# A change to a kernel

A Trainium2 kernel in raw Bass. Each change is traced through the code before it is run; then its result is given, and at the end why.

## The inputs

From the reference program:

~~~python
D_MODEL = 1024
BATCH = 1
SEQ = 256
DEPTH = 2
D_MIX = D_MODEL
SB_HEAD_DIM = 64
SB_HEADS = (D_MIX // 2) // SB_HEAD_DIM
SB_WIDTH = SB_HEADS * SB_HEAD_DIM
SB_BLOCK = 128
GLA_HEADS = 4
GLA_DV = (D_MIX // 2) // GLA_HEADS
GLA_DK = GLA_DV // 2
GLA_K_WIDTH = GLA_HEADS * GLA_DK
GLA_V_WIDTH = GLA_HEADS * GLA_DV
GLA_RANK = 16
GLA_GATE_NORM = 16.0
GLA_CHUNK = 64
D_IN_PROJ = 3 * SB_WIDTH + 2 * GLA_K_WIDTH + 2 * GLA_V_WIDTH + GLA_RANK
N_GROUPS = 4
EXPERTS_PER_GROUP = 8
TOP_K_IN_GROUP = 2
D_EXPERT = 256
N_MOD = 6
EPS = 1e-6
GRID_W = 64
ROPE_THETA = 10000.0
NEG_INF = -1e30
Q_BLOCK = 128
MLA_HEADS = 4
MLA_Q_RANK = 192
MLA_KV_RANK = 128
MLA_NOPE_DIM = 64
MLA_ROPE_DIM = 32
MLA_V_DIM = 64
DIFF_HEADS = 4
DIFF_QK_DIM = 32
DIFF_V_DIM = 64
SWA_Q_HEADS = 4
SWA_KV_HEADS = 2
SWA_GROUP = SWA_Q_HEADS // SWA_KV_HEADS
SWA_HEAD_DIM = 64
WINDOW = 128
SWA_BLOCK = 128
NA_HEADS = 4
NA_HEAD_DIM = 64
NA_ROWS_MAX = 8
NA_COLS = 16
D_FF = 4 * D_MODEL
def setup_inputs(seed=0):
    out = dict(first_inputs(seed))
    for name, value in second_inputs(seed + 1).items():
        if name != "x":
            out[name + "_2"] = value
    return out
def setup_inputs(seed=0):
    import zlib
    import numpy as np
    out = dict(_drawn_inputs(seed))
    spreads = {}
    factors = {'norm_mix': 2.989,
     'b_gk': 2.969,
     'q_gain': 8.0,
     'k_gain': 5.098,
     'gla_gain': 5.491,
     'b_router_grp': 24.198,
     'b_router_exp': 17.467,
     'mla_q_norm_g_2': 13.916,
     'diff_lambda_k1_2': 2.923,
     'diff_lambda_q2_2': 4.029,
     'diff_lambda_k2_2': 8.0,
     'diff_subln_g_2': 8.728,
     'swa_sinks_2': 8.0,
     'norm_ffn': 5.751,
     'mla_kv_norm_g_2': 3.412,
     'na_rpb_2': 4.207,
     'out_g_mla_2': 6.679,
     'out_g_swa_2': 5.666,
     'out_g_na_2': 6.193,
     'norm2_g_2': 3.384}
    for name, (base, spread) in spreads.items():
        noise = np.random.default_rng([zlib.crc32(name.encode()), seed]).standard_normal(out[name].shape)
        drawn = base * np.exp(spread * noise) if base else spread * noise
        out[name] = __import__('jax').numpy.asarray(drawn.astype(out[name].dtype))
    for name, factor in factors.items():
        out[name] = (out[name] * factor).astype(out[name].dtype)
    return out
~~~

## The kernel

This version passes the check below. Parts that the changes do not touch are left out, as marked.

~~~python
import math
from contextlib import ExitStack
import numpy as np
import concourse.bass as bass
from concourse import mybir
F32 = mybir.dt.float32
F32R = mybir.dt.float32r
U32 = mybir.dt.uint32
ALU = mybir.AluOpType
ACT = mybir.ActivationFunctionType
AX = mybir.AxisListType
EPS = 1e-6
NEG = -1e30
RING = 4
SPLIT = 3
CH = 2048
ORDER = {"mix1": "2201210121101234012341234211234123412341234123412341234123412341234",
         "mix2": "0132301201230123021301230130212301230121031302323021310013022213101301232023012302031213"}
def layout(parts):
    at, n = {}, 0
    for name, w in parts:
        at[name] = (n, w)
        n += w
    return at, n
CONSTS = [("ident", 128), ("tri", 128), ("neg1", 128), ("mneg", 128), ("keep", 128), ("glam", 128),
          ("swa", 512), ("nam", 64), ("cos32", 32), ("sin32", 32), ("cos64", 64), ("sin64", 64),
          ("reset", 256), ("iota8", 8), ("ones", 128), ("stri", 128), ("slot", 128)]
PARAMS = [("c", 8)]
# ... lines 29 to 34 left out
C_AT, C_N = layout(CONSTS)
P_AT, P_N = layout(PARAMS)
class Eng:
    def __init__(self, sem):
        self.sem, self.n, self.items = sem, 0, []
    def op(self, fn, *waits, inc=True, chain=True):
        w = [t for t in waits if t is not None]
        if chain and self.n:
            w.append((self.sem, self.n))
        if inc:
            self.n += 1
        self.items.append((w, fn, self.sem if inc else None, 1))
        return (self.sem, self.n)
    def dma(self, fn, sem, value, *waits):
        self.items.append(([t for t in waits if t is not None], fn, sem, 16))
        return (sem, value)
    def begin(self, sem):
        self.outer = (self.items, self.n, self.sem)
        self.items, self.n, self.sem = [], 0, sem
    def end(self, flag, wait, at=None):
        body = self.items
        self.items, self.n, self.sem = self.outer
        item = ("if", flag, wait, body)
        if at is None:
            self.items.append(item)
        else:
            self.items[at] = item
    def now(self):
        return (self.sem, self.n) if self.n else None
    def replay(self, eng, items=None):
        seen = {}
        for waits, fn, sem, by in self.items if items is None else items:
            if waits == "if":
                flag, wait, body = fn, sem, by
                eng.wait_ge(*wait)
                seen[wait[0]] = max(seen.get(wait[0], 0), wait[1])
                with eng.If(eng.value_load(flag, min_val=0, max_val=1) > 0):
                    self.replay(eng, body)
# ... lines 73 to 83 left out
def program(nc, a, out, plan):
    ctx = ExitStack()
    with ctx:
        base = (nc.sbuf_base + 63) // 64 * 64
        top = [base]
        ctx.enter_context(nc.sbuf_tensor("fence", [128, (nc.sbuf_usable_end - base) // 4 - 32], F32))
        def sb(name, shape, dt=F32, at=None):
            if at is None:
                at = top[0]
                top[0] += (int(np.prod(shape[1:])) * 4 + 31) // 32 * 32
                assert top[0] <= nc.sbuf_usable_end
            return nc.alloc_sbuf_tensor_at(name, shape, dt, offset=at)
        def sem(name):
            return ctx.enter_context(nc.semaphore(name))
# ... lines 98 to 103 left out
        sw = sb("sw", [128, SPLIT * 2 * CH], at=top[0] - SPLIT * 2 * CH * 4)
# ... lines 105 to 115 left out
        U_N = 9216
        A_N = (nc.sbuf_usable_end - top[0]) // 128 * 32
# ... lines 118 to 120 left out
        ps = ctx.enter_context(nc.psum_tensor("ps", [128, 8, 512], F32))
        PE, DV, AC, PO, SP = (Eng(sem(f"e_{n}")) for n in ("pe", "dve", "act", "pool", "sp"))
        ENG = (PE, DV, AC, PO)
        def C(name):
            o, w = C_AT[name]
            return cst[:, o:o + w]
        def PR(name, rows=128):
            o, w = P_AT[name]
            return prm[0:rows, o:o + w]
        ident = C("ident")
        def carve(off, *dims, of=ar):
            n = int(np.prod(dims))
            assert off + n <= of.shape[1], (off, n, of.shape)
            v = of[:, off:off + n]
            if len(dims) == 2:
                return v.rearrange("p (a b) -> p a b", b=dims[1])
            if len(dims) == 3:
                return v.rearrange("p (a b c) -> p a b c", b=dims[1], c=dims[2])
            if len(dims) == 4:
                return v.rearrange("p (a b c d) -> p a b c d", b=dims[1], c=dims[2], d=dims[3])
            return v
        def bc(ap, axis, n):
            v = ap.unsqueeze(axis)
            shape = list(v.shape)
            shape[axis] = n
            return v.to_broadcast(shape)
        def V(name, *args, w=(), **kw):
            return DV.op(lambda e: getter(e, name)(*args, **kw), *w)
        table = {}
        def getter(e, name):
            return table[name](e)
        table.update({
            "copy": lambda e: e.tensor_copy, "tt": lambda e: e.tensor_tensor, "ts": lambda e: e.tensor_scalar,
# ... lines 154 to 157 left out
        def G(name, *args, w=(), **kw):
            return PO.op(lambda e: getter(e, name)(*args, **kw), *w)
        def A(out_, in_, func, w=(), **kw):
            return AC.op(lambda e: e.activation(out_, in_, func, **kw), *w)
        def acopy(out_, in_, w=()):
            return AC.op(lambda e: e.activation(out_, in_, ACT.Copy), *w)
        def mm(out_, pairs, w=()):
            t, n = None, len(pairs)
            for i, (l, r) in enumerate(pairs):
                t = PE.op(lambda e, l=l, r=r, i=i: e.matmul(out_, l, r, start=(i == 0), stop=(i == n - 1)),
                          *(w if i == 0 else ()), inc=(i == n - 1), chain=False)
            return t
        def mm1(out_, l, r, start, stop, w=(), inc=False):
            return PE.op(lambda e: e.matmul(out_, l, r, start=start, stop=stop, skip_group_check=True), *w,
                         inc=inc, chain=False)
        def parts3(l, r):
            return [(l[0], r[0]), (l[0], r[1]), (l[1], r[0])]
        def tr(out_, in_, w=(), inc=True):
            k = in_.shape[0]
            return PE.op(lambda e: e.transpose(out_, in_, ident[0:k, 0:k]), *w, inc=inc, chain=False)
        class Banks:
            def __init__(self, lo=0, hi=8):
                self.lo, self.hi, self.at, self.freed = lo, hi, lo, [[] for _ in range(8)]
            def get(self, n=1):
                if self.at + n > self.hi:
                    self.at = self.lo
                b = self.at
                self.at += n
                w = [t for i in range(b, b + n) for t in self.freed[i]]
                for i in range(b, b + n):
                    self.freed[i] = None
                return b, w
            def put(self, b, n, *tokens):
                for i in range(b, b + n):
                    self.freed[i] = [t for t in tokens if t is not None]
        pb = Banks()
        class Stream:
            def __init__(self):
                self.sems = [sem(f"w{i}") for i in range(RING)]
                self.plan, self.raw_free, self.toks, self.tiles = [], [], [], []
                self.at = self.ready = 0
                self.hold = True
                self.spl_free, self.n_spl, self.spl_of = [()] * SPLIT, 0, {}
            def add(self, src, *dims, parts=128, split=True):
                n, slot = len(self.plan), len(self.plan) % RING
                size = int(np.prod(dims))
                tile = ring[0:parts, slot, 0:size]
                self.plan.append((tile, dims, split, parts, size))
                self.raw_free.append(None)
                v = tile.rearrange("p (a b) -> p a b", b=dims[1]) if len(dims) == 2 else tile
                waits = [lambda: self.raw_free[n - RING]] if n >= RING else []
                self.toks.append(SP.dma(lambda e: e.dma_start(v, src), self.sems[slot], 16 * (n // RING + 1), *waits))
            def prepare(self):
                while self.ready < len(self.plan) and self.ready < self.at + SPLIT:
                    n = self.ready
                    tile, dims, split, parts, size = self.plan[n]
                    def shaped(v):
                        return v.rearrange("p (a b) -> p a b", b=dims[1]) if len(dims) == 2 else v
                    if split:
                        if self.hold:
                            return
                        s = self.n_spl % SPLIT
                        if self.spl_free[s] is None:
                            return
                        self.n_spl += 1
                        self.spl_of[n] = s
                        hi, lo = spl[0:parts, s, 0, 0:size], spl[0:parts, s, 1, 0:size]
                        t = AC.op(lambda e, hi=hi, tile=tile: e.activation(hi, tile, ACT.Copy), self.toks[n], *self.spl_free[s], chain=False)
                        t = DV.op(lambda e, hi=hi, lo=lo, tile=tile: e.tensor_tensor(lo, tile, hi, ALU.subtract), t, chain=False)
                        self.spl_free[s] = None
                        self.raw_free[n] = t
                        self.tiles.append(((shaped(hi), shaped(lo)), t))
                    else:
                        self.tiles.append((shaped(tile), self.toks[n]))
                    self.ready += 1
            def release(self):
                self.hold = False
                self.prepare()
            def next(self):
                n = self.at
                self.at += 1
                self.prepare()
                return (*self.tiles[n], n)
            def free(self, n, tok):
                if n in self.spl_of:
                    self.spl_free[self.spl_of[n]] = (tok,)
                else:
                    self.raw_free[n] = tok
                self.prepare()
        W = Stream()
        def barrier():
            toks = [e.now() for e in ENG]
            for e in ENG:
                e.items.append(([t for t in toks if t is not None], None, None, 0))
            pb.freed = [[] for _ in range(8)]
            pb.at = 0
        def merge(gens, order=""):
            live = dict(enumerate(gens))
            def step(q):
                try:
                    next(live[q])
                except StopIteration:
                    del live[q]
# ... lines 261 to 266 left out
        def lanes(order, *gens):
            toks = [PE.now(), AC.now(), DV.now(), PO.now()]
            for e in ENG:
                e.items.append((toks, None, None, 0))
            W.hold = True
            merge(gens, order)
            barrier()
            W.release()
        s_ld = sem("s_ld")
        n_ld = 0
        def load(dst, src, *waits):
            nonlocal n_ld
            n_ld += 16
            SP.dma(lambda e: e.dma_start(dst, src), s_ld, n_ld, *waits)
# ... lines 281 to 283 left out
        LD = (s_ld, n_ld)
# ... lines 285 to 288 left out
        def rstd(dst, ss, dim, w=()):
            n = dst.shape[-1]
            G("ts", dst, ss, 1.0 / dim, EPS, ALU.mult, ALU.add, w=w)
            return G("tt", dst, dst, mh[:, 0:n], ALU.pow)
        sq_tok = {}
        def square(i, c, t):
            h = slice(c * 512, c * 512 + 512)
            sq_tok[i, c] = A(xn[:, i, h], x[:, i, h], ACT.Square, accum_out=st[:, 4 + 2 * i + c:5 + 2 * i + c], w=[t])
        def row_rstd(i):
            G("tt", st[:, i:i + 1], st[:, 4 + 2 * i:5 + 2 * i], st[:, 5 + 2 * i:6 + 2 * i], ALU.add, w=[sq_tok[i, 0], sq_tok[i, 1]])
            return rstd(st[:, 2 + i:3 + i], st[:, i:i + 1], 1024)
        def norm():
            t = [row_rstd(i) for i in range(2)]
            for i in range(2):
                tn = V("ts", xn[:, i, :], x[:, i, :], st[:, 2 + i:3 + i], None, ALU.mult, w=[t[i]])
            return tn
        def norm_T(stage, gain, shift=None, w=()):
            t = [row_rstd(i) for i in range(2)]
            t = [V("ts", dg[:, i, :], ident, st[:, 2 + i:3 + i], None, ALU.mult, w=[t[i]]) for i in range(2)]
            th = to_T(x, stage, gain, shift, w, diag=t)
            W.release()
            return th
        def split2(hi, lo, src, w):
            t = acopy(hi, src, w=w)
            return V("tt", lo, src, hi, ALU.subtract, w=[t])
        def to_T(src, stage, gain, shift, w, split=True, diag=None):
            toks, each = [], []
            for k2 in range(4):
# ... lines 317 to 336 left out
            return toks if split else each
        def rows(wap, c0, cn, k0, kn):
            return wap[:, c0:c0 + cn].rearrange("(p k) n -> p k n", k=8)[:, k0:k0 + kn, :]
        def cols(cn, w, sink, last=False):
            b, bw = pb.get(2)
            done = [None] * 2
# ... lines 343 to 378 left out
        CACT = V("tt", cact[:, 16:24], cact[:, 8:16], cc, ALU.mult)
        V("memset", ccol[:, :, :], 0.0)
        CACT = V("copy", ccol[:, :, 0:1], cact[:, 16:24].unsqueeze(2))
        s_gb = sem("s_gb")
        def ada_plan(l, blocks):
            for c in blocks:
                for half in range(2):
                    W.add(rows(a["w_ada"][l], c * 512, 512, 4 * half, 4), 4, 512, split=False)
        def gate_bias(l):
            w = DV.now()
            for g, s in ((0, 2), (1, 5)):
                t = AC.dma(lambda e, g=g, s=s: e.dma_start(
                    gate[:, g, :], a["b_ada"][l, s * 1024:(s + 1) * 1024].partition_broadcast(128)),
                    s_gb, 32 * l + 16 * g + 16, w)
            return (s_gb, 32 * l + 32)
# ... lines 394 to 423 left out
        def residual(c, i, p, t, g=None):
            xs = x[:, i, c * 512:(c + 1) * 512]
            if g is None:
                t1 = V("tt", xs, xs, p, ALU.add, w=[t])
                square(i, c, t1)
                return t1
            tmp = xn[:, i, c * 512:(c + 1) * 512]
            t1 = V("tt", tmp, p, gate[:, g, c * 512:(c + 1) * 512], ALU.mult, w=[t])
            square(i, c, V("tt", xs, xs, tmp, ALU.add))
            return t1
        def cols_plan(wap, c0, cn):
            for half in range(2):
                W.add(rows(wap, c0, cn, 4 * half, 4), 4, cn)
        def out_proj(mix, stage, gain, w, g=None):
            tt = to_T(mix, stage, gain, None, w)
            for c in range(2):
                cols(512, tt, lambda i, p, t, c=c: residual(c, i, p, t, g), c == 1)
        def mix1_plan(l):
            win = a["w_in"][l]
            if l == 0:
                ada_plan(0, range(4))
            W.add(rows(win, 3072, 16, 0, 8), 8, 16, split=False)
            for c in (0, 512, 1536, 1024, 2048, 2560):
                cols_plan(win, c, 512)
            ada_plan(l, range(4, 12))
            if l == 0:
                ada_plan(1, range(4))
            for c in range(2):
                cols_plan(a["w_out"][l], c * 512, 512)
# ... lines 453 to 464 left out
            def sink(c):
                return lambda i, p, t: (acopy if i else lambda o, s, w: V("copy", o, s, w=w))(
                    proj[:, i, c * 512:(c + 1) * 512], p, w=[t])
# ... lines 468 to 541 left out
                    def scores(j):
                        pr, ct = slice(64 * j, 64 * j + 64), g
                        kk, qq = qkT[pr, 4 + ct, :], qkT[pr, ct, :]
                        return ((ps[:, b + j, 0:256], kk[:, 0:128], qq), (ps[:, b + j, 256:384], kk[:, 128:256], qq[:, 128:256]))
# ... lines 546 to 662 left out
            def chained(gens):
                for g in gens:
                    yield from g
# ... lines 666 to 670 left out
        def moe_plan(l):
            wg, wu, wd = (a[k][l].rearrange("g e a b -> (g e) a b") for k in ("w_gate", "w_up", "w_down"))
            for e in range(33):
                if e < 32:
                    W.add(wg[e].rearrange("(p k) f -> p k f", k=8), 8, 256)
                    W.add(wu[e].rearrange("(p k) f -> p k f", k=8), 8, 256)
                if e:
                    W.add(wd[e - 1].rearrange("(p k) d -> p k d", k=2), 2, 1024)
            over_at.append(len(SP.items))
            SP.items.append(None)
        def overflow(l, totals, w):
            v = carve(U_N + 3568, 16)
            V("ts", v[:, 0:4], totals, 128.5, None, ALU.is_gt, w=w)
            V("tt", v[:, 4:8], v[:, 0:4], C("iota8")[:, 0:4], ALU.mult)
            V("red", v[:, 8:10], v[:, 0:8].rearrange("p (a b) -> p a b", b=4), AX.X, ALU.add)
            return V("copy", flags[:, l, :], v[:, 8:10])
# ... lines 687 to 718 left out
                def source(eng, q, e):
                    if not group:
                        group.append(eng.value_load(flags[0:1, l, 1:2], min_val=0, max_val=3))
                    v = wv[q][bass.ds(group[0], 1), e, :, :].rearrange("o a b -> (o a) b")
                    return v.rearrange("(p k) f -> p (k f)", p=128)
# ... lines 724 to 753 left out
        def moe(l):
            barrier()
            S = U_N
            stage = carve(S, 8, 256)
            P = carve(S + 2048, 2, 512)
# ... lines 759 to 787 left out
            def top(v):
                for i in range(2):
                    V("max", m8[:, i, :], v[:, i, :])
                    V("maxidx", ixt[:, i, :], m8[:, i, :], v[:, i, :])
                return V("copy", et8, ixt[:, :, :])
# ... lines 793 to 805 left out
            def places(v):
                return V("tt", v.rearrange("p i (g s) -> p (i g) s", s=128), bc(C("slot"), 1, 8),
                         bc(pos.rearrange("p i g -> p (i g)"), 2, 128), ALU.is_equal)
# ... lines 809 to 879 left out
            def turn(e):
                q = e % 2
                for f in range(2):
                    t = tr(ps[:, 4 + q, 128 * f:128 * f + 128], hs[q][:, f::2], w=[h_done[q], aT_done[q]])
                tr_done[q] = t
                src = ps[:, 4 + q, 0:256].rearrange("p (f n) -> p f n", f=2)
                t = AC.op(lambda eng: eng.activation(aT[q][0], src, ACT.Copy), t, aT_free[q], chain=False)
                aT_done[q] = DV.op(lambda eng: eng.tensor_tensor(aT[q][1], src, aT[q][0], ALU.subtract), t, chain=False)
            def back(g, t, i):
                for c in range(2):
                    for z in range(2):
                        tm = mm1(ps[:, 6 + c, :], pT[:, g, 128 * i:128 * i + 128], ys[z][:, 512 * c:512 * c + 512],
                                 z == 0, z == 1, w=[t, *tpT, sc_free[c]], inc=(z == 1))
                    o = xn[:, i, 512 * c:512 * c + 512]
                    if g == 0:
                        sc_free[c] = V("copy", o, ps[:, 6 + c, :], w=[tm])
                    else:
                        sc_free[c] = V("tt", o, o, ps[:, 6 + c, :], ALU.add, w=[tm])
                return tm
            pending = []
            for e in range(33):
# ... lines 901 to 933 left out
                if e and d % 8 == 7:
                    yv = ps[:, 0:2, :].rearrange("p c n -> p (c n)")
                    t = acopy(ys[0], yv, w=[td, ys_free])
                    t = y_free = V("tt", ys[1], yv, ys[0], ALU.subtract, w=[t])
                    pending = [(d // 8, t, i) for i in range(2)]
                W.hold = e == 32
                if n is not None:
                    W.free(n, td)
            for p in pending:
                back(*p)
            rest(l, flag[0], pos, ew)
            gv = gate[:, 1, :]
            for i in range(2):
                for c in range(2):
                    h = slice(512 * c, 512 * c + 512)
                    V("tt", xn[:, i, h], xn[:, i, h], gv[:, h], ALU.mult)
                    square(i, c, V("tt", x[:, i, h], x[:, i, h], xn[:, i, h], ALU.add))
            barrier()
        s_na = sem("s_na")
        n_na = [0]
        def mix2_plan(l):
            for c in range(5):
                cols_plan(a["w_in_2"][l], c * 480, 480)
            W.add(a["mla_w_uq_2"][l][0:128, :], 384, split=False)
            W.add(a["mla_w_uq_2"][l][128:192, :], 384, parts=64, split=False)
            W.add(a["mla_w_uk_2"][l], 256, split=False)
            W.add(a["mla_w_uv_2"][l], 256, split=False)
            for c in range(2):
                cols_plan(a["w_out_2"][l], c * 512, 512)
        def mix2(l):
            barrier()
            proj = carve(0, 2, 2400)
            q3 = carve(4800, 2, 1152)
            naT = carve(7104, 4, 6, 64)
            mix = carve(8640, 2, 1024)
            stage = carve(10688, 8, 256)
            rp = a["na_rpb"][l]
            toks = None
            for s in range(2):
                for h in range(4):
                    src = bass.AP(rp.tensor, rp.offset + 76 + 31 * s + 465 * h, [[1, 64], [31, 6], [1, 64]])
                    n_na[0] += 16
                    toks = AC.dma(lambda e, s=s, h=h, src=src: e.dma_start(naT[64 * s:64 * s + 64, h, :, :], src),
                                  s_na, n_na[0])
            th = norm_T(stage, PR(f"n1{l}"))
            class Lane:
                def __init__(self, n, qk, pt, ptT, tmp):
                    self.bk, self.sm = Banks(2 * n, 2 * n + 2), st[:, 160 + 56 * n:216 + 56 * n]
                    (self.qT, self.kT), self.pt, self.ptT, self.tmp = qk, pt, ptT, tmp
            def hd(ap, d):
                return ap.rearrange("p i (h d) -> p i h d", d=d)
            def na_bias(i, hh):
                v = naT[:, 2 - 2 * hh:4 - 2 * hh, :, :].rearrange("p h r c -> p h (r c)")
                return v[:, ::-1, 128 * i:128 * i + 256][:, :, ::-1]
            def rope(L, dst, src, heads, dim, E=V, w=()):
                hf = dim // 2
                cs, sn = (bc(C(f"{n}{dim}").rearrange("p (i d) -> p i d", i=2), 2, heads) for n in ("cos", "sin"))
                x1, x2 = src[:, :, :, 0:hf], src[:, :, :, hf:dim]
                r1, r2, r3, r4 = (L.tmp(q, heads * hf).rearrange("p i (h d) -> p i h d", d=hf) for q in range(4))
                E("tt", r1, x1, cs, ALU.mult, w=w)
                E("tt", r2, x2, sn, ALU.mult)
                E("tt", r3, x2, cs, ALU.mult)
                E("tt", r4, x1, sn, ALU.mult)
                yield
                E("tt", dst[:, :, :, 0:hf], r1, r2, ALU.subtract)
                L.t = E("tt", dst[:, :, :, hf:dim], r3, r4, ALU.add)
                yield
            LL = Lane(0, (carve(0, 4, 256, of=sw), carve(1024, 4, 256, of=sw)), carve(2048, 4, 256, of=sw),
                      carve(3072, 4, 2, 128, of=sw), lambda q, n: carve(10752 + 128 * q, 2, n, of=sw))
            LD_ = Lane(1, (carve(0, 2, 256, of=hw), carve(512, 2, 256, of=hw)), carve(1024, 4, 256, of=hw),
                       carve(2048, 2, 2, 128, of=hw), lambda q, n: carve(15296 + 512 * q, 2, n))
            LW = Lane(2, (carve(11456, 4, 256), carve(12480, 2, 256)), carve(12992, 4, 256), carve(14016, 4, 2, 128),
                      lambda q, n: carve(12992 + 384 * q, 2, n))
            xc, rq = xn[:, :, 512:864], carve(10688, 2, 384)
            kv = q3[:, :, 640:1024].rearrange("p i (h d) -> p i h d", d=96)
            lam_i = 0.8 - 0.6 * math.exp(-0.3 * l)
            for h in range(4):
                G("tt", naT[:, h, :, :], naT[:, h, :, :], bc(C("nam")[:, ::-1], 1, 6), ALU.add, w=[toks])
            for c in range(5):
                def sink(i, p, t, c=c):
                    o = proj[:, i, c * 480:(c + 1) * 480]
                    return acopy(o, p, w=[t]) if i else V("copy", o, p, w=[t])
                u = cols(480, th, sink)
                if c == 0:
                    sq, sm = carve(4800, 2, 320), LL.sm
                    V("tt", sq, proj[:, :, 0:320], proj[:, :, 0:320], ALU.mult, w=u)
                    V("red", sm[:, 24:26], sq[:, :, 0:192], AX.X, ALU.add)
                    t = V("red", sm[:, 26:28], sq[:, :, 192:320], AX.X, ALU.add)
                    rstd(sm[:, 28:30], sm[:, 24:26], 192, w=[t])
                    t_n = rstd(sm[:, 30:32], sm[:, 26:28], 128)
                    for _ in rope(LW, hd(xc[:, :, 320:352], 32), hd(proj[:, :, 320:352], 32), 1, 32, E=G, w=[*u, th[-1]]):
                        pass
                    t_pe = LW.t
                    sm, lv, tl = LD_.sm, PR(f"lam{l}"), carve(15168, 64)
                    V("tt", tl[:, 0:32], lv[:, 0:32], lv[:, 32:64], ALU.mult)
                    V("tt", tl[:, 32:64], lv[:, 64:96], lv[:, 96:128], ALU.mult)
                    t = V("red", sm[:, 32:34], tl.rearrange("p (a b) -> p a b", b=32), AX.X, ALU.add)
                    t_l = A(sm[:, 34:36], sm[:, 32:34], ACT.Exp, w=[t])
                elif c == 1:
                    for _ in rope(LD_, hd(xn[:, :, 0:512], 32), hd(proj[:, :, 352:864], 32), 16, 32, E=G, w=u):
                        pass
                    sm = LL.sm
                    V("tt", xc[:, :, 0:192], proj[:, :, 0:192], bc(sm[:, 28:30], 2, 192), ALU.mult, w=[t_n])
                    V("tt", xc[:, :, 192:320], proj[:, :, 192:320], bc(sm[:, 30:32], 2, 128), ALU.mult)
                    for i in range(2):
                        V("copy", kv[:, i, :, 64:96], bc(xc[:, i, 320:352], 1, 4), w=[t_pe])
                    sm = LD_.sm
                    V("tt", sm[:, 36:37], sm[:, 35:36], sm[:, 34:35], ALU.subtract, w=[t_l])
                    V("ts", sm[:, 37:38], sm[:, 36:37], -lam_i, None, ALU.add)
                elif c == 3:
                    for _ in rope(LW, hd(rq, 64), hd(proj[:, :, 1120:1504], 64), 6, 64, E=G, w=u):
                        pass
            def transp(L, dst, srcs, w):
                for m0 in range(0, len(srcs), 2):
                    b, bw = L.bk.get()
                    n = srcs[m0](0).shape[-1]
                    grp = srcs[m0:m0 + 2]
                    for m, s in enumerate(grp):
                        for i in range(2):
                            tm = tr(ps[0:n, b, m * 256 + i * 128:m * 256 + i * 128 + 128], s(i), w=[*w, *bw])
                    yield
                    L.t = acopy(dst[0:n, m0:m0 + len(grp), :],
                                ps[0:n, b, 0:256 * len(grp)].rearrange("p (a b) -> p a b", b=256), w=[tm])
                    L.bk.put(b, 1, L.t)
            def attend(L, q, k, scale, w, bias_=None, sink_=None, apart=False):
                sm, pt = L.sm, L.pt
                b, bw = L.bk.get(2)
                done = []
                for h in range(4):
                    o = b + (h % 2 if apart else h // 2), 256 * (h // 2 if apart else h % 2)
                    done.append(mm(ps[:, o[0], o[1]:o[1] + 256], [(q(h), k(h))],
                                   w=[*w, *bw, *([done[h - 2]] if apart and h > 1 else [])]))
                s = ps[:, b:b + 2, :].rearrange("p a (e n) -> p e a n" if apart else "p a (e n) -> p a e n", n=256)
                tm = done[-1]
                yield
                if bias_ is not None:
                    for hh in range(2):
                        V("stt", pt[:, 2 * hh:2 * hh + 2, :], s[:, hh, :, :], scale, bias_(hh), ALU.mult, ALU.add, w=[tm])
                    s, f = pt.rearrange("p (a e) n -> p a e n", e=2), 1.0
                else:
                    f = scale
                V("red", sm[:, 0:4].rearrange("p (a e) -> p a e", e=2), s, AX.X, ALU.max, w=[tm])
                if sink_ is not None:
                    V("tt", sm[:, 0:4], sm[:, 0:4], sink_, ALU.max)
                t = V("ts", sm[:, 0:4], sm[:, 0:4], -f, None, ALU.mult)
                yield
                if sink_ is not None:
                    t = V("tt", sm[:, 8:12], sink_, sm[:, 0:4], ALU.add)
                    A(sm[:, 12:16], sm[:, 8:12], ACT.Exp, w=[t])
                for h in range(4):
                    t = A(pt[:, h, :], s[:, h // 2, h % 2, :], ACT.Exp, bias=sm[:, h:h + 1], scale=f,
                          accum_out=sm[:, 4 + h:5 + h], w=[t])
                L.bk.put(b, 2, t)
                yield
                if sink_ is not None:
                    t = V("tt", sm[:, 4:8], sm[:, 4:8], sm[:, 12:16], ALU.add, w=[t])
                L.t = V("recip", sm[:, 16:20], sm[:, 4:8], w=[t])
            def weigh(L, p4, n, v, w):
                toks = []
                for h0 in range(0, n, 2):
                    b, bw = L.bk.get()
                    for h in range(h0, h0 + 2):
                        for kt in range(2):
                            tm = tr(ps[:, b, (h - h0) * 256 + kt * 128:(h - h0) * 256 + kt * 128 + 128],
                                    p4(h)[:, kt * 128:(kt + 1) * 128], w=[*w, *bw])
                    o = L.ptT[:, h0:h0 + 2, :, :].rearrange("p a b c -> p (a b c)")
                    yield
                    t = V("copy", o, ps[:, b, :], w=[tm]) if h0 else acopy(o, ps[:, b, :], w=[tm])
                    L.bk.put(b, 1, t)
                    toks.append(t)
                yield
                b, bw = L.bk.get()
                for h in range(n):
                    tm = mm(ps[:, b, h * 64:h * 64 + 64], [(L.ptT[:, h, kt, :], v(kt, h)) for kt in range(2)], w=[*toks, *bw])
                yield
                L.o = b, tm
            def heads_out(L, i, c0):
                b, tm = L.o
                L.t = V("tt", mix[:, i, c0:c0 + 256].rearrange("p (h d) -> p h d", d=64),
                        ps[:, b, 0:256].rearrange("p (h d) -> p h d", d=64), bc(L.sm[:, 16:20], 2, 64), ALU.mult, w=[tm])
                L.bk.put(b, 1, L.t)
            def group_norm(L, c0):
                sm, m = L.sm, mix[:, :, c0:c0 + 256]
                sq = L.pt.rearrange("p a b -> p (a b)")[:, 0:512].rearrange("p (i n) -> p i n", i=2)
                V("tt", sq, m, m, ALU.mult)
                t = V("red", sm[:, 20:22], sq, AX.X, ALU.add)
                yield
                t = rstd(sm[:, 22:24], sm[:, 20:22], 256, w=[t])
                yield
                V("tt", m, m, bc(sm[:, 22:24], 2, 256), ALU.mult, w=[t])
            def tile_of(i):
                return slice(i * 128, i * 128 + 128)
            def latent():
                L = LL
                cT, ckT = carve(4096, 2, 256, of=sw), carve(4608, 256, of=sw)
                b, bw = L.bk.get(2)
                for i in range(2):
                    for m, (o, wd_) in enumerate(((0, 128), (128, 64), (192, 128))):
                        tm = tr(ps[0:wd_, b + m // 2, (m % 2) * 256 + i * 128:(m % 2) * 256 + i * 128 + 128],
                                xc[:, i, o:o + wd_], w=bw)
                yield
                V("ts", cT[:, 0, :], ps[:, b, 0:256], PR(f"mq{l}")[:, 0:1], None, ALU.mult, w=[tm])
                V("ts", cT[0:64, 1, :], ps[0:64, b, 256:512], PR(f"mq{l}", 64)[:, 1:2], None, ALU.mult)
                t = V("ts", ckT, ps[:, b + 1, 0:256], PR(f"mkv{l}"), None, ALU.mult)
                L.bk.put(b, 2, t)
                yield
                w0, k0, n0 = W.next()
                w1, k1, n1 = W.next()
                w2, k2, n2 = W.next()
                w3, k3, n3 = W.next()
                for i in range(2):
                    ts_ = tile_of(i)
                    b, bw = L.bk.get(2)
                    mm(ps[:, b, 0:384], [(cT[:, 0, ts_], w0), (cT[0:64, 1, ts_], w1)], w=[t, k0, k1, *bw])
                    mm(ps[:, b + 1, 0:256], [(ckT[:, ts_], w2)], w=[k2])
                    tm = mm(ps[:, b + 1, 256:512], [(ckT[:, ts_], w3)], w=[k3])
                    yield
                    V("copy", q3[:, i, 0:384], ps[:, b, 0:384], w=[tm])
                    tv = acopy(q3[:, i, 384:640], ps[:, b + 1, 256:512], w=[tm])
                    yield
                    t1 = V("copy", q3[:, i, 640:1024].rearrange("p (h d) -> p h d", d=96)[:, :, 0:64],
                           ps[:, b + 1, 0:256].rearrange("p (h d) -> p h d", d=64), w=[tv])
                    L.bk.put(b, 2, tv, t1)
                    yield
                for n in (n0, n1, n2, n3):
                    W.free(n, tm)
                qv = q3[:, :, 0:384].rearrange("p i (h d) -> p i h d", d=96)
                yield from rope(L, qv[:, :, :, 64:96], qv[:, :, :, 64:96], 4, 32)
                t = L.t
                yield from transp(L, L.qT, [lambda i, h=h: q3[:, i, h * 96:h * 96 + 96] for h in range(4)], [t])
                yield from transp(L, L.kT, [lambda i, h=h: q3[:, i, 640 + h * 96:736 + h * 96] for h in range(4)], [t])
                yield
                for i in range(2):
                    ts_ = tile_of(i)
                    yield from attend(L, lambda h: L.qT[0:96, h, ts_], lambda h: L.kT[0:96, h, :], 96 ** -0.5, [L.t])
                    yield from weigh(L, lambda h: L.pt[:, h, :], 4, lambda kt, h: q3[:, kt, 384 + h * 64:448 + h * 64], [L.t, tv])
                    heads_out(L, i, 0)
                    yield
                yield from group_norm(L, 0)
            def differential():
                L = LD_
                yield from transp(L, L.qT, [lambda i, m=m: xn[:, i, m * 128:(m + 1) * 128] for m in range(2)], [])
                yield from transp(L, L.kT, [lambda i, m=m: xn[:, i, 256 + m * 128:256 + (m + 1) * 128] for m in range(2)], [])
                yield
                D.update(qT=L.qT, kT=L.kT, lam=L.sm[:, 37:38], t=L.t)
                yield from maps(L, 0, carve(2560, 4, 256, of=hw))
            D = {}
            def maps(L, m, wd_):
                sm = L.sm
                while not D:
                    yield
                L.t = D["t"]
                for i in range(2):
                    ts_ = tile_of(i)
                    def qs(h):
                        return slice(32 * h, 32 * h + 32)
                    yield from attend(L, lambda h: D["qT"][qs(h), m, ts_], lambda h: D["kT"][qs(h), m, :], 32 ** -0.5, [L.t],
                                      apart=True)
                    s4 = sm[:, 16:20].rearrange("p (h c) -> p h c", c=2)
                    V("ts", s4[:, :, 1], s4[:, :, 1], D["lam"], None, ALU.mult)
                    for h in range(2):
                        V("ts", wd_[:, h, :], L.pt[:, 2 * h + 1, :], sm[:, 17 + 2 * h:18 + 2 * h], None, ALU.mult)
# ... lines 1196 to 1217 left out
            def window():
                L = LW
# ... lines 1220 to 1232 left out
            def neighbourhood():
                L = Lane(3, (carve(6656, 4, 256, of=sw), carve(7680, 4, 256, of=sw)), carve(8704, 4, 256, of=sw),
# ... lines 1235 to 1251 left out
        def mlp_plan(l):
            wd = a["w_down_2"][l].rearrange("(f p) d -> p f d", p=128)
            for c in range(9):
                if c < 8:
                    cols_plan(a["w_up_2"][l], c * 512, 512)
                if c:
                    for f2 in (2 * c - 2, 2 * c - 1):
                        W.add(wd[:, 2 * f2:2 * f2 + 2, :], 2, 1024)
# ... lines 1260 to 1302 left out
        def final(normed):
            barrier()
            t = DV.now()
            if normed:
                fin = carve(0, 1024)
                load(fin, a["final_norm_g_2"].partition_broadcast(128), t, PE.now())
                for i in range(2):
                    t = row_rstd(i)
                    t = V("stt", xn[:, i, :], x[:, i, :], st[:, 2 + i:3 + i], fin, ALU.mult, ALU.mult, w=[t, (s_ld, n_ld)])
            src = xn if normed else x
            tok = SP.dma(lambda e: e.dma_start(out.rearrange("b (i p) d -> p (b i) d", p=128), src[:, :, :]), s_out, 16, t)
            SP.items.append(([tok], None, None, 0))
# ... lines 1315 to 1338 left out
        def _(eng):
            SP.replay(eng)
        @block.tensor
        def _(eng):
            PE.replay(eng)
        @block.vector
        def _(eng):
            DV.replay(eng)
        @block.scalar
        def _(eng):
            AC.replay(eng)
        @block.gpsimd
        def _(eng):
            PO.replay(eng)
# ... lines 1353 to 1379 left out
def params(a):
    z = {}
    def pk(v):
        return v.reshape(128, 8)
    def row(v, n=128):
        return np.broadcast_to(v.reshape(1, -1), (n, v.size))
# ... lines 1386 to 1388 left out
    for l in range(2):
        z[f"nm{l}"], z[f"nf{l}"] = pk(a["norm_mix"][l]), pk(a["norm_ffn"][l])
        z[f"bgk{l}"] = a["b_gk"][l].reshape(2, 128).T
        z[f"qg{l}"] = np.tile(a["q_gain"][l], 2).reshape(128, 1)
        z[f"kg{l}"] = np.tile(a["k_gain"][l], 2).reshape(128, 1)
        z[f"mg{l}"] = pk(np.concatenate([one, np.tile(a["gla_gain"][l], 4)]))
# ... lines 1395 to 1401 left out
        z[f"m2g{l}"] = pk(np.concatenate([a["out_g_mla_2"][l], np.tile(a["diff_subln_g_2"][l], 4), a["out_g_swa_2"][l],
# ... lines 1403 to 1406 left out
PLAN = [("mix1", 0), ("moe", 0), ("mix1", 1), ("moe", 1), ("mix2", 0), ("mlp", 0), ("mix2", 1), ("mlp", 1), ("final", 0)]
_INS = ["x", "b_ada", "w_ada", "w_in", "w_out", "w_gate", "w_up", "w_down", "w_in_2", "mla_w_uq_2", "mla_w_uk_2",
        "mla_w_uv_2", "na_rpb_2", "w_out_2", "w_up_2", "w_down_2", "final_norm_g_2"]
def kernel(**inputs):
# ... lines 1411 to 1420 left out
    for name, v in host.items():
        arrays[f"in_{name}"] = v
        aps[name] = nc.dram_tensor(f"in_{name}", v.shape, _mybir.dt.from_np(v.dtype), kind="ExternalInput").ap()
    aps["na_rpb"] = aps["na_rpb_2"]
    out = nc.dram_tensor("out_0", (1, 256, 1024), F32, kind="ExternalOutput").ap()
# ... lines 1426 to 1429 left out
~~~

## The check

Each version is built for the chip and then run in the instruction-level simulator with its race detector on. The run must end, and the outputs must be finite and agree with the reference within bounds. A version can fail by a data race, a semaphore race, a deadlock, NaN or inf, wrong values, a read of memory that it has not written, or a refusal by the build. The simulator fills memory that was never written with NaN and refuses most reads of bytes that still belong to an earlier tile.

## Change 1, to the kernel above

~~~diff
--- before.py
+++ after.py
@@ -954,10 +954,11 @@
         def mix2_plan(l):
             for c in range(5):
                 cols_plan(a["w_in_2"][l], c * 480, 480)
-            W.add(a["mla_w_uq_2"][l][0:128, :], 384, split=False)
-            W.add(a["mla_w_uq_2"][l][128:192, :], 384, parts=64, split=False)
-            W.add(a["mla_w_uk_2"][l], 256, split=False)
-            W.add(a["mla_w_uv_2"][l], 256, split=False)
+                if c == 2:
+                    W.add(a["mla_w_uq_2"][l][0:128, :], 384, split=False)
+                    W.add(a["mla_w_uq_2"][l][128:192, :], 384, parts=64, split=False)
+                    W.add(a["mla_w_uk_2"][l], 256, split=False)
+                    W.add(a["mla_w_uv_2"][l], 256, split=False)
             for c in range(2):
                 cols_plan(a["w_out_2"][l], c * 512, 512)
         def mix2(l):
@@ -999,7 +1000,7 @@
                 L.t = E("tt", dst[:, :, :, hf:dim], r3, r4, ALU.add)
                 yield
             LL = Lane(0, (carve(0, 4, 256, of=sw), carve(1024, 4, 256, of=sw)), carve(2048, 4, 256, of=sw),
-                      carve(3072, 4, 2, 128, of=sw), lambda q, n: carve(10752 + 128 * q, 2, n, of=sw))
+                      carve(3072, 4, 2, 128, of=sw), lambda q, n: carve(15296 + 128 * q, 2, n))
             LD_ = Lane(1, (carve(0, 2, 256, of=hw), carve(512, 2, 256, of=hw)), carve(1024, 4, 256, of=hw),
                        carve(2048, 2, 2, 128, of=hw), lambda q, n: carve(15296 + 512 * q, 2, n))
             LW = Lane(2, (carve(11456, 4, 256), carve(12480, 2, 256)), carve(12992, 4, 256), carve(14016, 4, 2, 128),
@@ -1034,14 +1035,43 @@
                         pass
                     sm = LL.sm
                     V("tt", xc[:, :, 0:192], proj[:, :, 0:192], bc(sm[:, 28:30], 2, 192), ALU.mult, w=[t_n])
-                    V("tt", xc[:, :, 192:320], proj[:, :, 192:320], bc(sm[:, 30:32], 2, 128), ALU.mult)
+                    t_c = V("tt", xc[:, :, 192:320], proj[:, :, 192:320], bc(sm[:, 30:32], 2, 128), ALU.mult)
                     for i in range(2):
                         V("copy", kv[:, i, :, 64:96], bc(xc[:, i, 320:352], 1, 4), w=[t_pe])
                     sm = LD_.sm
                     V("tt", sm[:, 36:37], sm[:, 35:36], sm[:, 34:35], ALU.subtract, w=[t_l])
                     V("ts", sm[:, 37:38], sm[:, 36:37], -lam_i, None, ALU.add)
+                elif c == 2:
+                    cT, ckT = carve(8640, 2, 256), carve(9152, 256)
+                    b, bw = pb.get(2)
+                    for i in range(2):
+                        for m, (o, wd_) in enumerate(((0, 128), (128, 64), (192, 128))):
+                            tm = tr(ps[0:wd_, b + m // 2, (m % 2) * 256 + i * 128:(m % 2) * 256 + i * 128 + 128],
+                                    xc[:, i, o:o + wd_], w=[t_c, *bw])
+                    V("ts", cT[:, 0, :], ps[:, b, 0:256], PR(f"mq{l}")[:, 0:1], None, ALU.mult, w=[tm])
+                    V("ts", cT[0:64, 1, :], ps[0:64, b, 256:512], PR(f"mq{l}", 64)[:, 1:2], None, ALU.mult)
+                    t_c = V("ts", ckT, ps[:, b + 1, 0:256], PR(f"mkv{l}"), None, ALU.mult)
+                    pb.put(b, 2, t_c)
+                    lw = [W.next() for _ in range(4)]
                 elif c == 3:
                     for _ in rope(LW, hd(rq, 64), hd(proj[:, :, 1120:1504], 64), 6, 64, E=G, w=u):
+                        pass
+                    (w0, k0, _), (w1, k1, _), (w2, k2, _), (w3, k3, _) = lw
+                    for i in range(2):
+                        ts_ = slice(i * 128, i * 128 + 128)
+                        b, bw = pb.get(2)
+                        mm(ps[:, b, 0:384], [(cT[:, 0, ts_], w0), (cT[0:64, 1, ts_], w1)], w=[t_c, k0, k1, *bw])
+                        mm(ps[:, b + 1, 0:256], [(ckT[:, ts_], w2)], w=[k2])
+                        tm = mm(ps[:, b + 1, 256:512], [(ckT[:, ts_], w3)], w=[k3])
+                        V("copy", q3[:, i, 0:384], ps[:, b, 0:384], w=[tm])
+                        t = acopy(q3[:, i, 384:640], ps[:, b + 1, 256:512], w=[tm])
+                        t = V("copy", q3[:, i, 640:1024].rearrange("p (h d) -> p h d", d=96)[:, :, 0:64],
+                              ps[:, b + 1, 0:256].rearrange("p (h d) -> p h d", d=64), w=[t])
+                        pb.put(b, 2, t)
+                    for v in lw:
+                        W.free(v[2], tm)
+                    qv = q3[:, :, 0:384].rearrange("p i (h d) -> p i h d", d=96)
+                    for _ in rope(LL, qv[:, :, :, 64:96], qv[:, :, :, 64:96], 4, 32, w=[LD_.t]):
                         pass
             def transp(L, dst, srcs, w):
                 for m0 in range(0, len(srcs), 2):
@@ -1125,48 +1155,13 @@
                 return slice(i * 128, i * 128 + 128)
             def latent():
                 L = LL
-                cT, ckT = carve(4096, 2, 256, of=sw), carve(4608, 256, of=sw)
-                b, bw = L.bk.get(2)
-                for i in range(2):
-                    for m, (o, wd_) in enumerate(((0, 128), (128, 64), (192, 128))):
-                        tm = tr(ps[0:wd_, b + m // 2, (m % 2) * 256 + i * 128:(m % 2) * 256 + i * 128 + 128],
-                                xc[:, i, o:o + wd_], w=bw)
-                yield
-                V("ts", cT[:, 0, :], ps[:, b, 0:256], PR(f"mq{l}")[:, 0:1], None, ALU.mult, w=[tm])
-                V("ts", cT[0:64, 1, :], ps[0:64, b, 256:512], PR(f"mq{l}", 64)[:, 1:2], None, ALU.mult)
-                t = V("ts", ckT, ps[:, b + 1, 0:256], PR(f"mkv{l}"), None, ALU.mult)
-                L.bk.put(b, 2, t)
-                yield
-                w0, k0, n0 = W.next()
-                w1, k1, n1 = W.next()
-                w2, k2, n2 = W.next()
-                w3, k3, n3 = W.next()
-                for i in range(2):
-                    ts_ = tile_of(i)
-                    b, bw = L.bk.get(2)
-                    mm(ps[:, b, 0:384], [(cT[:, 0, ts_], w0), (cT[0:64, 1, ts_], w1)], w=[t, k0, k1, *bw])
-                    mm(ps[:, b + 1, 0:256], [(ckT[:, ts_], w2)], w=[k2])
-                    tm = mm(ps[:, b + 1, 256:512], [(ckT[:, ts_], w3)], w=[k3])
-                    yield
-                    V("copy", q3[:, i, 0:384], ps[:, b, 0:384], w=[tm])
-                    tv = acopy(q3[:, i, 384:640], ps[:, b + 1, 256:512], w=[tm])
-                    yield
-                    t1 = V("copy", q3[:, i, 640:1024].rearrange("p (h d) -> p h d", d=96)[:, :, 0:64],
-                           ps[:, b + 1, 0:256].rearrange("p (h d) -> p h d", d=64), w=[tv])
-                    L.bk.put(b, 2, tv, t1)
-                    yield
-                for n in (n0, n1, n2, n3):
-                    W.free(n, tm)
-                qv = q3[:, :, 0:384].rearrange("p i (h d) -> p i h d", d=96)
-                yield from rope(L, qv[:, :, :, 64:96], qv[:, :, :, 64:96], 4, 32)
-                t = L.t
-                yield from transp(L, L.qT, [lambda i, h=h: q3[:, i, h * 96:h * 96 + 96] for h in range(4)], [t])
-                yield from transp(L, L.kT, [lambda i, h=h: q3[:, i, 640 + h * 96:736 + h * 96] for h in range(4)], [t])
+                yield from transp(L, L.qT, [lambda i, h=h: q3[:, i, h * 96:h * 96 + 96] for h in range(4)], [])
+                yield from transp(L, L.kT, [lambda i, h=h: q3[:, i, 640 + h * 96:736 + h * 96] for h in range(4)], [])
                 yield
                 for i in range(2):
                     ts_ = tile_of(i)
                     yield from attend(L, lambda h: L.qT[0:96, h, ts_], lambda h: L.kT[0:96, h, :], 96 ** -0.5, [L.t])
-                    yield from weigh(L, lambda h: L.pt[:, h, :], 4, lambda kt, h: q3[:, kt, 384 + h * 64:448 + h * 64], [L.t, tv])
+                    yield from weigh(L, lambda h: L.pt[:, h, :], 4, lambda kt, h: q3[:, kt, 384 + h * 64:448 + h * 64], [L.t])
                     heads_out(L, i, 0)
                     yield
                 yield from group_norm(L, 0)
~~~

### Trace

1. The diff, hunk by hunk.
 - `mix2_plan`: the four unsplit latent weights (`mla_w_uq_2` in two parts, `mla_w_uk_2`, `mla_w_uv_2`) move from behind the fifth column pair to behind the third. This touches ring slots, the semaphores `w0`..`w3` and `raw_free`.
 - `LL` scratch: moves from `sw` at 10752 + 128q to `ar` at 15296 + 128q.
 - `c == 1`: names the last `xc` write `t_c`.
 - `c == 2`: six transposes into two `pb` banks, `cT` and `ckT` at `ar` 8640 and 9152, and four `W.next()` calls.
 - `c == 3`: after `cols` and the LW rope, the latent matmuls, the evacuations to `q3`, four `W.free` calls and the LL rope.
 - `latent()`: the same work is removed, and the waits `[t]` and `tv` go with it.

2. Does the consumption order still match the plan? Number the mix2 entries from 0. `cols_plan` adds two per call.
 - c0 is 0, 1; c1 is 2, 3; c2 is 4, 5.
 - The four latent weights are 6, 7, 8, 9.
 - c3 is 10, 11; c4 is 12, 13; `w_out_2` is 14 to 17.
 The loop calls `cols` for c = 0, 1, 2, then `lw = [W.next() for _ in range(4)]`, then `cols` for c = 3. The tiles taken after c2 are therefore 6 to 9, in the right order with the right shapes (384, 384 on 64 partitions, 256, 256). A base offset from earlier phases shifts every number equally.

3. Scratch space for LL. `rope` with 4 heads and dim 32 takes `n = 64`, so each part is 128 floats, and 15296 + 512 ends at 15808. LD_ scratch spans 15296 to 17344, so the new range lies inside an already carved one. Its previous writer and reader is the Pool rope of c == 1. The new rope has `w=[LD_.t]`, the last op of that Pool rope, and Pool ops chain on `(self.sem, self.n)`. That wait orders the reuse.

4. `cT` and `ckT`. `carve(8640, 2, 256)` ends at 9152 and `carve(9152, 256)` ends at 9408. Both lie in `mix` (8640 to 10688), which the printed code first writes in `heads_out` and its peers, inside `lanes`. `proj` ends at 4800, `q3` at 7104 and `naT` at 8640, so there is no overlap. Rows 64 to 127 of `cT[:, 1, :]` stay unwritten, but the matmul reads only `cT[0:64, 1, ts_]`.

5. Are the transposes ordered after `xc` is written? They wait on `t_c`, the DVE token of the write to columns 192:320. DVE ops chain, so the write to 0:192 is earlier. The columns read are 0:128, 128:192 and 192:320, all covered. The DVE evacuations wait on `tm`, and `pb.put(b, 2, t_c)` guards the banks.

6. Do the `q3` writes collide with `sq = carve(4800, 2, 320)`? `sq` is read by DVE reductions in c == 0. The ScalarE copy into `q3[:, i, 384:640]` waits on `tm`, whose matmul waits on `t_c`, a later DVE token. The order holds.

7. Now the ring, with RING = 4. `add` gives entry n the slot `len(self.plan) % RING`, and its DMA carries `waits = [lambda: self.raw_free[n - RING]]`. Relative to the mix2 base:
 - Entry 4 waits for `raw_free[0]`, and entry 5 for `raw_free[1]`. Both are split entries, for which `prepare` sets `self.raw_free[n] = t` once the hi/lo copies exist.
 - Entries 6 to 9 wait for 2 to 5, also split entries, so they are released by the ScalarE and DVE copies.
 - Entry 10 waits for `raw_free[6]`, and 11 for `raw_free[7]`.
 Entries 6 to 9 therefore hold all four slots at once. They are unsplit, so `prepare` only appends `(shaped(tile), self.toks[n])` and sets no `raw_free` for them. Only `free(n, tok)` can set it.

8. Which token frees entry 6? In c == 3 it is `for v in lw: W.free(v[2], tm)`, where `tm` is the PE token of the last latent matmul for i = 1. The DMA of entry 10 therefore starts only after that matmul has completed.

9. What precedes that matmul on PE? In the loop body `u = cols(480, th, sink)` runs before the `if/elif` on c. For c = 3 it needs the c3 weights, entries 10 and 11. The inside of `cols` is partly left out. Even so, it hands `t` to `sink` for each evacuation of this column block, and it returns the `u` on which the LW rope waits before reading `proj[:, :, 1120:1504]`. The c3 matmuls are thus appended to `PE.items` before the branch appends the latent ones. Nothing in the printed code inserts the latent matmuls earlier.

10. When is entry 10 prepared? During `W.next()` for entry 7, `at` becomes 8, and `ready < at + SPLIT` admits entries up to 10. `W.hold` was cleared by `norm_T`'s `W.release()`. If a split slot is free by name, the ops appended are `AC.op(... self.toks[n], *self.spl_free[s])` and then the DVE subtraction. The ScalarE copy waits for DMA 10 in either case. Could an alternative route give PE the c3 weights? `tiles[10]` holds only the `spl` hi and lo views with the DVE token, so the matmul needs both copies, and both need DMA 10.

11. The cycle:
 - The SP DMA of entry 10 waits on `raw_free[6]`, which is `tm` (PE).
 - ScalarE's hi copy of entry 10 waits on that DMA's semaphore.
 - DVE's lo subtraction waits on the hi copy.
 - PE's c3 matmul waits on the DVE token.
 - `tm` sits behind the c3 matmul in PE's stream.
 The Trainium skill's tensor-engine page says MATMULs start and complete in program order and that only LDWEIGHTS are pulled ahead, so `tm` cannot overtake the c3 matmul. The loop closes on every schedule.

12. Could the deferred lambda see None and drop the wait? `replay` is partly left out, but the lambda exists so that the value is read late. By the end of tracing `raw_free[6]` holds `tm`. The wait is real.

13. How did the old order avoid this? The latent weights were entries 10 to 13 and the next ones were `w_out_2`, which no PE instruction needs before the latent matmuls in `lanes`. `hold` also stopped their split copies. The new order places c3 behind the held tiles.

14. Remaining places. The removed `[t]` before `transp` in `latent` is covered, since `lanes` first appends waits on the current PE, AC, DV and PO tokens to every engine in `ENG`. The `tv` wait is covered the same way. DVE evacuates q and k in chain order, and `rope` follows them. New matmul outputs are 384 or 256 fp32 columns, each inside one 512-column bank.

15. Weighing. The scratch moves, bank use and token hand-over all hold. The ring does not: four unsplit tiles fill four slots and are freed only by matmuls queued behind a block whose weights need one of those slots. This is certain and is met in the first `mix2`. Nothing in the new code is seen to break a build rule before that. The forecast is a hang: SP, ScalarE, DVE and PE wait on one another for ever.

Verdict before the run: it deadlocks (chance of passing: 3 in 100).

### Result

The version deadlocked.

~~~text
DeadlockException: Deadlock detected!
simulate(): machine quiescent with 12 timeline(s) still parked — deadlock:
  Core 0: DVE waits for ACT, ACT waits for SP, SP waits for PE, PE waits for DVE.
  The program has branches, so an instruction said to be still to come may never run.
  Core 0: DVE is stuck at I-13474 (TensorTensor, kernel.py:226): e_act (Sem102) is 569 and must be >= 570. ACT I-16132 (Activation, kernel.py:225) would add 1, but ACT is stuck at it; 331 more instructions would add to it.
  Core 0: ACT is stuck at I-16132 (Activation, kernel.py:225): w0 (Sem105) is 1136 and must be >= 1152. SP I-822 (DMACopy, kernel.py:209) would add 16, but SP is stuck at it; 22 more instructions would add to it.
  Core 0: SP is stuck at I-822 (DMACopy, kernel.py:209): e_pe (Sem100) is 1024 and must be >= 1034. PE I-7945 (Matmult, kernel.py:171) would add 1, but comes 12
~~~

## Trying a fix

Steps 7 to 11 found this loop. SP's `DMACopy` needs `e_pe` 1034 and sees 1024; ACT's hi copy needs `w0` 1152, not 1136; DVE's subtraction needs `e_act` 570, not 569. PE's line is cut. The four held tiles must have no column weights behind them.

~~~diff
--- before.py
+++ after.py
@@ -955,9 +955,8 @@
             for c in range(5):
                 cols_plan(a["w_in_2"][l], c * 480, 480)
-                if c == 2:
-                    W.add(a["mla_w_uq_2"][l][0:128, :], 384, split=False)
-                    W.add(a["mla_w_uq_2"][l][128:192, :], 384, parts=64, split=False)
-                    W.add(a["mla_w_uk_2"][l], 256, split=False)
-                    W.add(a["mla_w_uv_2"][l], 256, split=False)
+            W.add(a["mla_w_uq_2"][l][0:128, :], 384, split=False)
+            W.add(a["mla_w_uq_2"][l][128:192, :], 384, parts=64, split=False)
+            W.add(a["mla_w_uk_2"][l], 256, split=False)
+            W.add(a["mla_w_uv_2"][l], 256, split=False)
             for c in range(2):
                 cols_plan(a["w_out_2"][l], c * 512, 512)
@@ -1053,8 +1052,10 @@
                     t_c = V("ts", ckT, ps[:, b + 1, 0:256], PR(f"mkv{l}"), None, ALU.mult)
                     pb.put(b, 2, t_c)
-                    lw = [W.next() for _ in range(4)]
                 elif c == 3:
                     for _ in rope(LW, hd(rq, 64), hd(proj[:, :, 1120:1504], 64), 6, 64, E=G, w=u):
                         pass
+                elif c == 4:
+                    W.hold = True
+                    lw = [W.next() for _ in range(4)]
                     (w0, k0, _), (w1, k1, _), (w2, k2, _), (w3, k3, _) = lw
                     for i in range(2):
~~~

Latent tiles become entries 10 to 13, so only `w_out_2` waits for `tm`, and no PE work ahead of `tm` needs it. After c4 `ready` is at most 13, so `W.hold = True` keeps the `w_out_2` copies out of the split buffers, which `sw` likely overlays and the lanes overwrite. Transposes stay at c == 2, and the projections stay before `lanes`. The remaining risk is the left-out lane code, whose order against the shorter `latent` is not visible. Chance of passing: 86 in 100.

The patched version passed the check.

The pass confirms that the cycle is gone, though not on a chip; the patch cures it. "must have no column weights behind them" is too strong: `w_out_2`, added by `cols_plan`, stands behind them; it suffices that nothing that `tm` depends on, on any engine, waits for an entry behind them. The plan move is given up, `W.next()` comes two blocks later and the projections one block later. `W.hold = True` was not tested alone; that `sw` overlays the split buffers guesses at left-out lines.

## Why change 1 failed

The ring rule in `add` decides the case: entry n's DMA waits on `raw_free[n - RING]`, and an unsplit tile gets that token only from `W.free`. Before the change the four latent tiles stood after all five column pairs, so that only `w_out_2` had to wait for them.

A chip would hang too: these are real semaphore waits, and the Trainium skill's tensor-engine page keeps MATMULs in program order.

The trace in hindsight. The forecast was right, by the real cause; steps 7 to 11 decided it. The message confirms the waits of SP, ScalarE and DVE, and that PE waits for DVE, though the printed part does not name PE's stuck instruction. The plan calls before the first `mix2` add 49 + 96 + 33 + 96 = 274 entries: w0 at 1136 is entry 280 landed, and the missing 1152 is entry 284, which is 274 + 10.

Step 9 leaned on the partly left-out `cols` for where the c3 matmuls stand, and step 12 on the partly left-out `replay` for the lazy wait. The result settles the second, since SP really waits for e_pe >= 1034, and it fits the first, since PE waits for DVE. In the failing run DVE got past the `cT` and `ckT` evacuations, which stand before the subtraction at which it stopped, but the latent projections never completed. So it left the `q3` writes, the LL scratch and the removed waits of steps 3, 6 and 14 untested. The patched version keeps the scratch ranges, the transposes and the removed waits and passes, with the projections one block later.

To carry over. When prefetched weights are reordered in a ring, find for each tile the instruction that frees it and the entry that reuses its slot, `RING` entries later. The freeing instruction must not depend, through waits or through the order of an in-order engine, on that entry or on one whose load is queued behind it. One held tile is enough to close such a loop.
